# A change to a kernel

A Trainium2 kernel in Tile for eight cores. Each change is traced through the code before it is run; then its result is given, and at the end why.

## The inputs

From the reference program:

~~~python
D_MODEL = 1024
BATCH = 1
SEQ = 256
DEPTH = 1
MOBA_HEADS = 8
MOBA_HEAD_DIM = 64
MOBA_WIDTH = MOBA_HEADS * MOBA_HEAD_DIM
MOBA_BLOCK = 256
MOBA_TOPK = 3
MOBA_Q_CHUNK = 16
ROPE_THETA = 10000.0
GLA_HEADS = 4
GLA_DK = D_MODEL // 4
GLA_DV = D_MODEL // 2
GLA_HEAD_K = GLA_DK // GLA_HEADS
GLA_HEAD_V = GLA_DV // GLA_HEADS
GLA_GATE_RANK = 16
GLA_GATE_NORM = 16.0
GLA_CHUNK = 64
N_BRANCH = 2
RMS_EPS = 1e-6
NEG_INF = -1e30
IN_SPLITS = (
    MOBA_WIDTH, MOBA_WIDTH, MOBA_WIDTH, MOBA_WIDTH,
    GLA_DK, GLA_DK, GLA_DV, GLA_DV,
    GLA_GATE_RANK,
    D_MODEL, D_MODEL,
)
N_IN = sum(IN_SPLITS)
kernel_name = "hybrid_moba_gla_gated_merge"
_drawn_inputs = setup_float32
def setup_float32(seed: int = 0) -> dict:
    key = jax.random.key(0)
    ks = jax.random.split(key, 11)
    nrm = jax.random.normal
    return {
        "x": nrm(ks[0], (BATCH, SEQ, D_MODEL), jnp.float32),
        "norm_in_g": 1.0 + 0.01 * nrm(ks[1], (DEPTH, D_MODEL), jnp.float32),
        "w_in": nrm(ks[2], (DEPTH, D_MODEL, N_IN), jnp.float32) * D_MODEL ** -0.5,
        "b_merge": 0.01 * nrm(ks[3], (DEPTH, N_BRANCH, D_MODEL), jnp.float32),
        "w_gla_fg2": nrm(ks[4], (DEPTH, GLA_GATE_RANK, GLA_DK), jnp.float32) * GLA_GATE_RANK ** -0.5,
        "b_gla_fg": 0.1 * nrm(ks[5], (DEPTH, GLA_DK), jnp.float32),
        "gla_norm_g": 1.0 + 0.01 * nrm(ks[6], (DEPTH, GLA_HEAD_V), jnp.float32),
        "w_proj_a": nrm(ks[7], (DEPTH, MOBA_WIDTH, D_MODEL), jnp.float32) * MOBA_WIDTH ** -0.5,
        "w_proj_b": nrm(ks[8], (DEPTH, GLA_DV, D_MODEL), jnp.float32) * GLA_DV ** -0.5,
        "w_out": nrm(ks[9], (DEPTH, D_MODEL, D_MODEL), jnp.float32) * D_MODEL ** -0.5,
        "norm_f_g": 1.0 + 0.01 * nrm(ks[10], (D_MODEL,), jnp.float32),
    }
def setup_float32(seed=0):
    import zlib
    import numpy as np
    out = dict(_drawn_inputs(seed))
    spreads = {}
    factors = {'norm_in_g': 8.0,
     'b_merge': 43.487,
     'b_gla_fg': 4.095,
     'gla_norm_g': 60.027,
     'norm_f_g': 34.052}
    for name, (base, spread) in spreads.items():
        noise = np.random.default_rng([zlib.crc32(name.encode()), seed]).standard_normal(out[name].shape)
        drawn = base * np.exp(spread * noise) if base else spread * noise
        out[name] = __import__('jax').numpy.asarray(drawn.astype(out[name].dtype))
    for name, factor in factors.items():
        out[name] = (out[name] * factor).astype(out[name].dtype)
    return out
def setup_inputs():
    return {k: jnp.asarray(v).astype(jnp.bfloat16) for k, v in setup_float32(0).items()}
~~~

## The kernel

This version passes the check below.

~~~python
import ml_dtypes
import numpy as np
import concourse.bass as bass
from concourse import mybir
F32 = mybir.dt.float32
BF = mybir.dt.bfloat16
U16 = mybir.dt.uint16
ACT = mybir.ActivationFunctionType
ALU = mybir.AluOpType
AX = mybir.AxisListType
GROUPS = [list(range(8))]
COLS8 = ("core_a", "core_b", "hbm")
HEAD4 = ("core_a", "core_b")
EMAX = 2.0**115
def input_shard_spec():
    return {
        "w_proj_a": (None, None, COLS8),
        "w_proj_b": (None, None, COLS8),
        "w_out": (None, None, COLS8),
        "b_merge": (None, None, COLS8),
        "w_gla_fg2": (None, None, HEAD4),
        "b_gla_fg": (None, HEAD4),
        "gla_norm_g": (None, "hbm"),
        "norm_f_g": (COLS8,),
    }
def _rope_tables():
    half = 32
    inv = 1.0 / (10000.0 ** (np.arange(half, dtype=np.float64) / half))
    ang = np.arange(256, dtype=np.float64)[None, :] * inv[:, None]
    cos, sin = np.cos(ang), np.sin(ang)
    c = np.concatenate([cos, cos], 0)
    s = np.concatenate([sin, -sin], 0)
    return np.stack([c, s], 1).astype(ml_dtypes.bfloat16)
def kernel(tc, ins, outs):
    nc = tc.nc
    x, out = ins["x"][0], outs[0][0]
    rope = nc.inline_tensor(_rope_tables(), name="rope_tab")
    W = ins["w_in"][0].rearrange("(p k) n -> p k n", k=8)
    V, A, G, PE, SP = nc.vector, nc.scalar, nc.gpsimd, nc.tensor, nc.sync
    mm = PE.matmul
    with (
        tc.sbuf_pool(name="sb", bufs=1) as sb,
        tc.psum_pool(name="ps", bufs=8) as pp,
        tc.manual_schedule(),
    ):
        def ps(shape, dt=F32):
            return pp.tile(shape, dt, tag="ps", name="pst")
        def T(shape, dt, name):
            return sb.tile(shape, dt, name=name)
        OAB = [T([128, 8, 256], BF, f"OAB{j}") for j in range(2)]
        M = T([128, 8, 256], BF, "M")
        F = [T([128, 8, 256], BF, f"F{h}") for h in range(2)]
        SQ = T([128, 8, 2], F32, "SQ")
        xt = [T([128, 1024], BF, f"xt{i}") for i in range(2)]
        g_in = T([128, 8], BF, "g_in")
        w_gf = T([128, 8, 32], BF, "w_gf")
        w_gqk = T([128, 8, 128], BF, "w_gqk")
        w_mqk = T([128, 8, 128], BF, "w_mqk")
        w_gv = T([128, 8, 128], BF, "w_gv")
        w_mv = T([128, 8, 64], BF, "w_mv")
        w_gate = T([128, 8, 128], BF, "w_gate")
        w_ga = T([128, 8, 128], BF, "w_ga")
        w_gb = T([128, 8, 128], BF, "w_gb")
        rt = T([128, 2, 256], BF, "rt")
        cst = T([128, 2, 384], BF, "cst")
        wpab = T([128, 8, 128], BF, "wpab")
        wo = T([128, 8, 128], BF, "wo")
        xres = T([128, 2, 128], BF, "xres")
        wfg = T([128, 64], BF, "wfg")
        bfg = T([128, 64], BF, "bfg")
        gng = T([128, 1], BF, "gng")
        bm = T([128, 2], BF, "bm")
        gf = T([128, 128], BF, "gf")
        V.memset(wfg[:], 0.0)
        V.memset(w_gf[:, :, 16:32], 0.0)
        SP.dma_start(out=xt[0][:], in_=x[0:128, :])
        A.dma_start(out=g_in[:], in_=ins["norm_in_g"][0].rearrange("(p k) -> p k", k=8))
        A.dma_start(out=xt[1][:], in_=x[128:256, :])
        A.dma_start(out=bfg[:], in_=ins["b_gla_fg"][0].partition_broadcast(128))
        A.preload_act_table_set("natural_log_exp_and_others")
        pid = SP.partition_id()
        par = pid % 2
        head = pid // 2
        SP.dma_start(out=w_gf[:, :, 0:16], in_=W[:, :, 3584:3600])
        def wload(tile, specs):
            at = 0
            for off, n in specs:
                SP.dma_start(out=tile[:, :, at : at + n], in_=W[:, :, bass.ds(off, n)])
                at += n
        wload(w_gqk, [(head * 64 + 2048, 64), (head * 64 + 2304, 64)])
        wload(w_mqk, [(pid * 64, 64), (pid * 64 + 512, 64)])
        SP.dma_start(out=rt[0:64], in_=rope[:, :, :])
        wload(w_gate, [(pid * 64 + 1536, 64), (pid * 64 + 3072, 64)])
        wload(w_gv, [(pid * 64 + 2560, 64), (head * 128 + 64 - par * 64 + 2560, 64)])
        wload(w_mv, [(pid * 64 + 1024, 64)])
        SP.dma_start(out=gng[64:128, :], in_=ins["gla_norm_g"][0].rearrange("(p o) -> p o", o=1))
        SP.dma_start(out=bm[:], in_=ins["b_merge"][0].rearrange("b p -> p b"))
        wload(w_gb, [(pid * 128 + 4624, 128)])
        wload(w_ga, [(pid * 128 + 3600, 128)])
        SP.dma_start(out=wpab[0:64], in_=ins["w_proj_a"][0].rearrange("(k p) n -> p k n", p=64))
        SP.dma_start(out=wpab[64:128], in_=ins["w_proj_b"][0].rearrange("(k p) n -> p k n", p=64))
        w_out = ins["w_out"][0].rearrange("(k p) n -> p k n", p=128)
        ones = T([128, 128], BF, "ones")
        ident = T([128, 128], BF, "ident")
        onesf = T([128, 128], F32, "onesf")
        perm = T([128, 128], BF, "perm")
        tri = T([128, 128], BF, "tri")
        zero = T([128, 512], BF, "zero")
        V.memset(zero[:], 0.0)
        G.memset(ones[:], 1.0)
        G.affine_select(out=ident[:], in_=ones[:], pattern=[[-1, 128]], compare_op=ALU.is_equal, fill=0.0, base=0, channel_multiplier=1)
        for g in range(4):
            G.dma_start(out=wfg[32 * g : 32 * g + 16, :], in_=ins["w_gla_fg2"][0])
        V.memset(onesf[:], 1.0)
        epsb = T([128, 1], F32, "epsb")
        V.memset(epsb[:], 1e-6)
        qb_ = T([64, 256], BF, "qb_")
        kb_ = T([64, 256], BF, "kb_")
        V.memset(qb_[:], 0.0)
        V.memset(kb_[:], 0.0)
        Ab = [T([128, 128], BF, f"Ab{t}") for t in range(3)]
        for t in (0, 2):
            V.memset(Ab[t][:], 0.0)
        vm = [T([128, 64], BF, f"vm{i}") for i in range(2)]
        def warm(n, w=512):
            t = ps([128, w])
            for _ in range(n):
                mm(t[:], zero[:, 0:128], zero[:, 0:w], start=True, stop=True, skip_group_check=True)
        warm(5)
        pv = perm[:].rearrange("p (b h i) -> p b h i", b=2, h=2)
        iv = ident[:].rearrange("p (b h i) -> p b h i", b=2, h=2)
        G.tensor_copy(pv[:, :, 0, :], iv[:, :, 1, :])
        G.tensor_copy(pv[:, :, 1, :], iv[:, :, 0, :])
        G.affine_select(out=tri[:], in_=zero[:, 0:128], pattern=[[-1, 128]], compare_op=ALU.is_ge, fill=-1e30, base=0, channel_multiplier=1)
        with tc.collective(replica_groups=GROUPS, shared_outs=[OAB[0][0:64], OAB[1][64:128], M[:], F[0][0:64], F[1][64:128], SQ[:]], sems=6) as cc:
            s1, s2, s3, s4, s5, s6 = cc.sems
            sel = G.affine_select
            cq, ck = cst[:, 0], cst[:, 1]
            mid = T([128, 128], BF, "mid")
            upto = cq[:, 256:384]
            past = ck[:, 256:384]
            def blk(ap, side, w):
                return ap.rearrange("p (n h w) -> p n h w", h=2, w=w)[:, :, side, :]
            def tri3(ap, w):
                return ap.rearrange("p (n w) -> p n w", w=w)
            sel(out=upto, in_=ones[:], pattern=[[1, 128]], compare_op=ALU.is_ge, fill=0.0, base=0, channel_multiplier=-1)
            sel(out=tri3(mid[:], 32), in_=tri3(ones[:], 32), pattern=[[32, 4], [0, 32]], compare_op=ALU.is_ge, fill=0.0, base=15, channel_multiplier=-1)
            G.tensor_tensor(cq[:, 0:128], upto, mid[:], ALU.subtract)
            G.tensor_tensor(ck[:, 0:128], mid[:], upto, ALU.subtract)
            sel(out=past, in_=ones[:], pattern=[[-1, 128]], compare_op=ALU.is_ge, fill=0.0, base=-1, channel_multiplier=1)
            for w, at in ((64, 128), (32, 192)):
                n = 64 // w
                sel(out=tri3(cq[:, at : at + 64], w), in_=blk(upto, 1, w), pattern=[[-2 * w, n], [0, w]], compare_op=ALU.is_ge, fill=0.0, base=-w, channel_multiplier=1)
                sel(out=tri3(ck[:, at : at + 64], w), in_=blk(past, 0, w), pattern=[[2 * w, n], [0, w]], compare_op=ALU.is_ge, fill=0.0, base=w - 1, channel_multiplier=-1)
            hT = T([128, 8, 256], BF, "hT")
            G8 = T([128, 8, 128], BF, "G8")
            ssq = T([128, 2], F32, "ssq")
            rstd = T([128, 2], F32, "rstd")
            lnx = T([128, 2], F32, "lnx")
            junk = T([128, 1024], BF, "junk")
            R = T([128, 256], F32, "R")
            dg = T([128, 2, 128], F32, "dg")
            rb = ps([128, 256])
            gfp = [ps([128, 128]) for _ in range(2)]
            V.tensor_copy(G8[:], g_in[:].unsqueeze(2).to_broadcast([128, 8, 128]))
            for i in range(2):
                xv = xt[i][:].rearrange("t (p k) -> t k p", k=8)
                for h in range(2):
                    tp = ps([128, 4, 128], BF)
                    ks = slice(4 * h, 4 * h + 4)
                    for k in range(4):
                        PE.transpose(tp[:, k, :], xv[:, 4 * h + k, :], ident[:])
                    V.tensor_tensor(hT[:, ks, 128 * i : 128 * i + 128], tp[:], G8[:, ks], ALU.mult)
            A.activation(junk[:], xt[0][:], ACT.Square, accum_out=ssq[:, 0:1])
            A.activation(junk[:], xt[1][:], ACT.Square, accum_out=ssq[:, 1:2])
            A.activation(lnx[:], ssq[:], ACT.Ln, bias=epsb[:], scale=1.0 / 1024)
            A.activation(rstd[:], lnx[:], ACT.Exp, scale=-0.5)
            for i in range(2):
                A.mul(dg[:, i, :], ident[:], rstd[:, i : i + 1])
            gfT = [T([128, 128], BF, f"gfT{i}") for i in range(2)]
            zp = [ps([128, 64]) for _ in range(2)]
            z = T([128, 2, 64], F32, "z")
            for i in range(2):
                for k in range(2):
                    for g in range(4):
                        mm(gfp[i][32 * g : 32 * g + 32, :], w_gf[:, 2 * g + k, :], hT[:, 2 * g + k, 128 * i : 128 * i + 128], start=(k == 0), stop=(k == 1), tile_position=(0, 32 * g), skip_group_check=True)
                V.tensor_copy(gfT[i][:], gfp[i][:])
            for i in range(2):
                mm(zp[i][:], gfT[i][:], wfg[:], start=True, stop=True)
                V.scalar_tensor_tensor(z[:, i], zp[i][:], rstd[:, i : i + 1], bfg[:], ALU.mult, ALU.add)
            def projT(w, n, between=None, at=4):
                t = ps([n, 256])
                for k in range(8):
                    if between and k == at:
                        between()
                    mm(t[:], w[:, k, :], hT[:, k, :], start=(k == 0), stop=(k == 7))
                return t
            def projN1(w, n, i, t=None):
                t = t or ps([128, n])
                for k in range(8):
                    mm(t[:], hT[:, k, 128 * i : 128 * i + 128], w[:, k, :], start=(k == 0), stop=(k == 7))
                return t
            gngf = T([128, 1], F32, "gngf")
            bmf = T([128, 2], F32, "bmf")
            gqkp = ps([128, 256])
            def gqkmm(k0, k1):
                for k in range(k0, k1):
                    mm(gqkp[:], w_gqk[:, k, :], hT[:, k, :], start=(k == 0), stop=(k == 7))
            gqkmm(0, 5)
            for i in range(2):
                mm(rb[:, 128 * i : 128 * i + 128], onesf[:], dg[:, i, :], start=True, stop=True)
            gqkmm(5, 8)
            za = T([128, 2, 64], F32, "za")
            L = T([128, 2, 64], BF, "L")
            V.tensor_scalar(za[:], z[:], -80.0, None, ALU.max)
            A.activation(za[:], za[:], ACT.Exp, scale=-1.0)
            V.tensor_scalar(z[:], z[:], 80.0, 0.0, ALU.add, ALU.min)
            V.tensor_copy(R[:], rb[:])
            A.activation(za[:], za[:], ACT.Ln, bias=1.0)
            G.tensor_copy(rt[64:128], rt[0:64])
            V.tensor_tensor(L[:], z[:], za[:], ALU.subtract)
            gqk = T([128, 256], BF, "gqk")
            V.tensor_tensor(gqk[:], gqkp[:], R[:], ALU.mult)
            mqkp = ps([128, 256])
            mqk = T([128, 256], BF, "mqk")
            def mqkmm(k0, k1):
                for k in range(k0, k1):
                    mm(mqkp[:], w_mqk[:, k, :], hT[:, k, :], start=(k == 0), stop=(k == 7))
            mqkmm(0, 8)
            t12 = T([128, 2, 256], BF, "t12")
            El = T([128, 256], BF, "El")
            Ev = T([128, 384], BF, "Ev")
            Dl = ps([128, 256])
            Dv = ps([128, 384])
            sides = [slice(0, 64), slice(64, 128)]
            for i in range(2):
                for a, pr in enumerate(sides):
                    mm(Dl[pr, 128 * i : 128 * i + 128], L[:, i], cst[:, a, 0:128], start=True, stop=True)
            A.activation(El[:], Dl[:], ACT.Exp, scale=1.0 / 16)
            for i in range(2):
                for a, pr in enumerate(sides):
                    o = Dv[pr, 0:256].rearrange("p (l t w) -> p t l w", l=2, t=2)[:, i]
                    mm(o, L[:, i], cst[:, a, 128:256], start=True, stop=True)
            for a, pr in enumerate(sides):
                mm(Dv[pr, 256:384], L[:, 1 - a], cst[:, a, 256:384], start=True, stop=True)
            A.activation(Ev[:], Dv[:], ACT.Exp, scale=1.0 / 16)
            V.tensor_tensor(mqk[:], mqkp[:], R[:], ALU.mult)
            V.tensor_tensor(t12[:], mqk[:].unsqueeze(1).to_broadcast([128, 2, 256]), rt[:], ALU.mult)
            qkp = ps([128, 256])
            qkr = [T([64, 256], BF, f"qkr{s}") for s in range(2)]
            ql = T([64, 256], BF, "ql")
            kl = T([64, 256], BF, "kl")
            V.tensor_scalar(El[:], El[:], EMAX, 1.0 / EMAX, ALU.min, ALU.max)
            def rotary():
                mm(qkp[:], ident[:], t12[:, 0, :], start=True, stop=False)
                mm(qkp[:], perm[:], t12[:, 1, :], start=False, stop=True)
            gtp = projT(w_gate, 128, rotary, 5)
            Sp = [ps([128, 128 + 128 * i]) for i in range(2)]
            for i in range(2):
                mm(Sp[i][:, 128 * i : 128 * i + 128], ident[:], tri[:], start=True, stop=False, skip_group_check=True)
            gvp = [projN1(w_gv, 128, 0)]
            zg = T([128, 256], F32, "zg")
            eg = T([128, 256], F32, "eg")
            Gt = T([128, 256], F32, "Gt")
            A.mul(qkr[0][:], qkp[sides[0], :], 0.125)
            A.copy(qkr[1][:], qkp[sides[1], :])
            qr, kr = qkr
            qa_ = T([64, 128], BF, "qa_")
            ka_ = T([64, 128], BF, "ka_")
            qc_ = T([64, 128], BF, "qc_")
            kc_ = T([64, 128], BF, "kc_")
            def v4(ap, w, side):
                return ap.rearrange("p (n h w) -> p n h w", h=2, w=w)[:, :, side, :]
            def v3(ap, w):
                return ap.rearrange("p (n w) -> p n w", w=w)
            V.tensor_tensor(v4(qb_[:], 64, 1), v3(Ev[0:64, 0:128], 64), v4(gqk[0:64, :], 64, 1), ALU.mult)
            V.tensor_tensor(v4(kb_[:], 64, 0), v3(Ev[64:128, 0:128], 64), v4(gqk[64:128, :], 64, 0), ALU.mult)
            V.tensor_tensor(ql[:], El[0:64, :], gqk[0:64, :], ALU.mult)
            V.tensor_tensor(kl[:], El[64:128, :], gqk[64:128, :], ALU.mult)
            V.tensor_tensor(v3(qc_[:], 32), v3(Ev[0:64, 128:256], 32), v4(gqk[0:64, :], 32, 1), ALU.mult)
            V.tensor_tensor(v3(kc_[:], 32), v3(Ev[64:128, 128:256], 32), v4(gqk[64:128, :], 32, 0), ALU.mult)
            G.tensor_tensor(qa_[:], Ev[0:64, 256:384], gqk[0:64, 128:256], ALU.mult)
            G.tensor_tensor(ka_[:], Ev[64:128, 256:384], gqk[64:128, 0:128], ALU.mult)
            V.tensor_tensor(zg[:], gtp[:], R[:], ALU.mult)
            A.activation(eg[:], zg[:], ACT.Exp, scale=-1.0)
            G.tensor_scalar(gngf[64:128, :], gng[64:128, :], 64e-6**-0.5, None, ALU.mult)
            G.tensor_copy(bmf[:], bm[:])
            for i in range(2):
                for j in range(i + 1):
                    mm(Sp[i][:, 128 * j : 128 * j + 128], qr[:, 128 * i : 128 * i + 128], kr[:, 128 * j : 128 * j + 128], start=False, stop=(j == i), skip_group_check=True)
            Ap = ps([128, 2, 128])
            Ao = ps([128, 128])
            mm(Ao[:], ka_[:], qa_[:], start=True, stop=True)
            mm(Ap[:, 0, :], kb_[:, 0:128], qb_[:, 0:128], start=True, stop=False, skip_group_check=True)
            mm(Ap[:, 1, :], kb_[:, 128:256], qb_[:, 128:256], start=False, stop=False, skip_group_check=True)
            for t in range(2):
                for j in range(2):
                    c = 32 * (2 * t + j)
                    mm(Ap[64 * j : 64 * j + 32, t, 64 * j + 32 : 64 * j + 64], kc_[:, c : c + 32], qc_[:, c : c + 32], start=False, stop=False, skip_group_check=True)
                for j in range(4):
                    c = 32 * (4 * t + j)
                    mm(Ap[32 * j : 32 * j + 32, t, 32 * j : 32 * j + 32], kl[:, c : c + 32], ql[:, c : c + 32], start=False, stop=(t == 1 and j == 3), skip_group_check=True)
            nmx = [T([128, 1], F32, f"nmx{i}") for i in range(2)]
            lsum = [T([128, 1], F32, f"lsum{i}") for i in range(2)]
            rl = [T([128, 1], F32, f"rl{i}") for i in range(2)]
            Pb = [T([128, 128 + 128 * i], BF, f"Pb{i}") for i in range(2)]
            def pexp(i):
                A.activation(Pb[i][:], Sp[i][:], ACT.Exp, bias=nmx[i][:], accum_out=lsum[i][:])
            gvp.append(projN1(w_gv, 128, 1))
            vg = [T([128, 128], BF, f"vg{i}") for i in range(2)]
            def gvout(i):
                V.tensor_scalar(vg[i][:], gvp[i][:], rstd[:, i : i + 1], None, ALU.mult)
            gvout(0)
            V.tensor_scalar(eg[:], eg[:], 2.0**60, None, ALU.min)
            for i in range(2):
                V.tensor_reduce(nmx[i][:], Sp[i][:], AX.X, ALU.max, negate=True)
            A.copy(Ab[1][:], Ao[:])
            A.activation(eg[:], eg[:], ACT.Ln, bias=1.0)
            for t in (0, 2):
                V.copy_predicated(Ab[t][:], upto.bitcast(U16), Ap[:, t // 2, :])
            pexp(0)
            A.activation(eg[:], eg[:], ACT.Exp, scale=-1.0)
            pexp(1)
            gvout(1)
            G.tensor_tensor(Gt[:], zg[:], eg[:], ALU.mult)
            obp = [ps([128, 128]) for _ in range(2)]
            sq = [T([128, 128], BF, f"sq{i}") for i in range(2)]
            mm(obp[0][:], vg[0][:], Ab[0][:], start=True, stop=True)
            mm(obp[1][:], vg[0][:], Ab[1][:], start=True, stop=False)
            mm(obp[1][:], vg[1][:], Ab[2][:], start=False, stop=True)
            for i in range(2):
                A.activation(sq[i][:], obp[i][:], ACT.Square)
            def pnorm(j):
                V.reciprocal(rl[j][:], lsum[j][:])
                V.tensor_scalar(Pb[j][:], Pb[j][:], rl[j][:], None, ALU.mult)
            pnorm(0)
            pnorm(1)
            zz = [T([128, 256], F32, f"zz{j}") for j in range(2)]
            def sig(j):
                V.tensor_tensor(zz[j][:], gp[j][:], R[:], ALU.mult)
                A.activation(zz[j][:], zz[j][:], ACT.Sigmoid, bias=bmf[:, j : j + 1])
            PT = T([128, 384], BF, "PT")
            lno = [T([128, 128], F32, f"lno{i}") for i in range(2)]
            ro = [T([128, 128], F32, f"ro{i}") for i in range(2)]
            obg = [T([128, 128], F32, f"obg{i}") for i in range(2)]
            oa = T([64, 256], BF, "oa")
            ob = T([128, 256], BF, "ob")
            hi = sides[1]
            mvp = [ps([128, 64]) for _ in range(2)]
            ssp = [ps([128, 128]) for _ in range(2)]
            gp = [None, ps([128, 256])]
            PTp = ps([128, 384], BF)
            oap = ps([64, 256])
            def gb(k0, k1):
                for k in range(k0, k1):
                    mm(gp[1][:], w_gb[:, k, :], hT[:, k, :], start=(k == 0), stop=(k == 7))
            def vmout(i):
                A.mul(vm[i][:], mvp[i][:], rstd[:, i : i + 1])
            projN1(w_mv, 64, 0, mvp[0])
            vmout(0)
            for i in range(2):
                gb(i, i + 1)
                mm(ssp[i][:], ones[:], sq[i][:], start=True, stop=True)
                A.activation(lno[i][hi], ssp[i][hi], ACT.Ln, bias=1.0, scale=1.0 / (128 * 64e-6))
            for j in range(3):
                PE.transpose(PTp[:, 128 * j : 128 * j + 128], (Pb[0][:] if j == 0 else Pb[1][:, 128 * j - 128 : 128 * j]), ident[:])
            projN1(w_mv, 64, 1, mvp[1])
            gb(2, 6)
            for i in range(2):
                A.activation(ro[i][hi], lno[i][hi], ACT.Exp, scale=-0.5)
                V.scalar_tensor_tensor(obg[i][hi], obp[i][0:64, :], gngf[hi], Gt[hi, 128 * i : 128 * i + 128], ALU.mult, ALU.mult)
            vmout(1)
            V.tensor_copy(PT[:], PTp[:])
            for i in range(2):
                V.tensor_tensor(ob[hi, 128 * i : 128 * i + 128], obg[i][hi], ro[i][hi], ALU.mult)
            mm(oap[:], vm[0][:], PT[:, 0:256], start=True, stop=False, skip_group_check=True)
            mm(oap[:, 128:256], vm[1][:], PT[:, 256:384], start=False, stop=True, skip_group_check=True)
            gb(6, 8)
            V.tensor_tensor(oa[:], oap[:], Gt[0:64, :], ALU.mult)
            gp[0] = projT(w_ga, 128)
            A.preload_act_table_set("sigmoid_and_others")
            mg = T([128, 256], BF, "mg")
            fin = T([128, 256], BF, "fin")
            sqf = T([128, 2], F32, "sqf")
            inc2 = cc.remote_dma_broadcast_einops(OAB[1][64:128], ob[64:128, :], remote_sem=s2, repeat="R p t -> S p R t")
            inc1 = cc.remote_dma_broadcast_einops(OAB[0][0:64], oa[:], remote_sem=s1, repeat="R p t -> S p R t")
            for t in (xres[:, 0, 0:1], gf[:, 0:1], wo[:, 0, 0:1]):
                V.memset(t, 0.0)
            SP.dma_start(out=xres[:], in_=x.rearrange("(a p) d -> p a d", p=128)[:, :, bass.ds(pid * 128, 128)])
            SP.dma_start(out=gf[:], in_=ins["norm_f_g"][:].partition_broadcast(128))
            SP.dma_start(out=wo[:], in_=w_out)
            sig(1)
            sig(0)
            A.preload_act_table_set("natural_log_exp_and_others")
            ym = [[T([128, 128], BF, f"ym{j}{i}") for i in range(2)] for j in range(2)]
            for j in (1, 0):
                pr = sides[j]
                cc.wait_inc((s1, s2)[j], (inc1, inc2)[j], acquire=[OAB[j][pr]])
                for i in range(2):
                    tk = slice(128 * i, 128 * i + 128)
                    yp = ps([128, 128])
                    for r in range(8):
                        mm(yp[:], wpab[pr, r, :], OAB[j][pr, r, tk], start=(r == 0), stop=(r == 7))
                    V.tensor_tensor(ym[j][i][:], yp[:], zz[j][:, tk], ALU.mult)
            for i in range(2):
                V.tensor_tensor(mg[:, 128 * i : 128 * i + 128], ym[0][i][:], ym[1][i][:], ALU.add)
            inc3 = cc.remote_dma_broadcast_einops(M[:], mg[:], remote_sem=s3, repeat="R p t -> S p R t")
            cc.wait_inc(s3, inc3, acquire=[M[:]])
            warm(7)
            op = [ps([128, 128]) for _ in range(2)]
            for i in range(2):
                mm(op[i][:], ident[:], xres[:, i], start=True, stop=False)
            for i in range(2):
                for r in range(8):
                    mm(op[i][:], M[:, r, 128 * i : 128 * i + 128], wo[:, r, :], start=False, stop=(r == 7))
                A.activation(junk[:, 0:128], op[i][:], ACT.Square, accum_out=sqf[:, i : i + 1])
                V.tensor_tensor(fin[:, 128 * i : 128 * i + 128], op[i][:], gf[:], ALU.mult)
            inc5 = cc.remote_dma_broadcast_einops(SQ[:], sqf[:], remote_sem=s5, repeat="R p t -> S p R t")
            inc4 = [
                cc.remote_dma_broadcast_einops(F[h][sides[h]], fin[sides[h]], remote_sem=(s4, s6)[h], repeat="R p t -> S p R t")
                for h in range(2)
            ]
            cc.wait_inc(s5, inc5, acquire=[SQ[:]])
            tot = T([128, 2], F32, "tot")
            lnf = T([128, 2], F32, "lnf")
            rf = T([128, 2], F32, "rf")
            V.tensor_reduce(tot[:], SQ[:].rearrange("p r i -> p i r"), AX.X, ALU.add)
            A.activation(lnf[:], tot[:], ACT.Ln, bias=epsb[:], scale=1.0 / 1024)
            A.activation(rf[:], lnf[:], ACT.Exp, scale=-0.5)
            for h, pr in enumerate(sides):
                cc.wait_inc((s4, s6)[h], inc4[h], acquire=[F[h][pr]])
                yo = [T([128, 1024], BF, f"yo{h}{i}") for i in range(2)]
                for i, r0, eng in ((1, 4, A), (0, 0, V), (0, 4, V), (1, 0, V)):
                    src = F[h][pr, r0 : r0 + 4, 128 * i : 128 * i + 128]
                    dst = yo[i][pr, 128 * r0 : 128 * r0 + 512].rearrange("p (r d) -> p r d", r=4)
                    if eng is V:
                        V.tensor_scalar(dst, src, rf[pr, i : i + 1], None, ALU.mult)
                    else:
                        A.mul(dst, src, rf[pr, i : i + 1])
                    if eng is V and (i, r0) != (0, 0):
                        t0 = 128 * i + 64 * h
                        (SP if i else G).dma_start(out=out[t0 : t0 + 64, :], in_=yo[i][pr, :])
~~~

## The check

Each version is built for the chip and then run in the instruction-level simulator with its race detector on. The run must end, and the outputs must be finite and agree with the reference within bounds. A version can fail by a data race, a semaphore race, a deadlock, NaN or inf, wrong values, a read of memory that it has not written, or a refusal by the build. The simulator fills memory that was never written with NaN and refuses most reads of bytes that still belong to an earlier tile. Tile gives a tile its slot at its first write; tiles of one tag take their slots in the order in which the code first writes them, while other ready work may be reordered; a deadlock over slots is found when the kernel is built.

## Change 1, to the kernel above

~~~diff
--- before.py
+++ after.py
@@ -74,14 +74,13 @@
         V.memset(wfg[:], 0.0)
         V.memset(w_gf[:, :, 16:32], 0.0)
         SP.dma_start(out=xt[0][:], in_=x[0:128, :])
-        A.dma_start(out=g_in[:], in_=ins["norm_in_g"][0].rearrange("(p k) -> p k", k=8))
+        G.dma_start(out=g_in[:], in_=ins["norm_in_g"][0].rearrange("(p k) -> p k", k=8))
         A.dma_start(out=xt[1][:], in_=x[128:256, :])
-        A.dma_start(out=bfg[:], in_=ins["b_gla_fg"][0].partition_broadcast(128))
+        A.dma_start(out=w_gf[:, :, 0:16], in_=W[:, :, 3584:3600])
         A.preload_act_table_set("natural_log_exp_and_others")
         pid = SP.partition_id()
         par = pid % 2
         head = pid // 2
-        SP.dma_start(out=w_gf[:, :, 0:16], in_=W[:, :, 3584:3600])
         def wload(tile, specs):
             at = 0
             for off, n in specs:
@@ -93,8 +92,6 @@
         wload(w_gate, [(pid * 64 + 1536, 64), (pid * 64 + 3072, 64)])
         wload(w_gv, [(pid * 64 + 2560, 64), (head * 128 + 64 - par * 64 + 2560, 64)])
         wload(w_mv, [(pid * 64 + 1024, 64)])
-        SP.dma_start(out=gng[64:128, :], in_=ins["gla_norm_g"][0].rearrange("(p o) -> p o", o=1))
-        SP.dma_start(out=bm[:], in_=ins["b_merge"][0].rearrange("b p -> p b"))
         wload(w_gb, [(pid * 128 + 4624, 128)])
         wload(w_ga, [(pid * 128 + 3600, 128)])
         SP.dma_start(out=wpab[0:64], in_=ins["w_proj_a"][0].rearrange("(k p) n -> p k n", p=64))
@@ -111,6 +108,7 @@
         G.affine_select(out=ident[:], in_=ones[:], pattern=[[-1, 128]], compare_op=ALU.is_equal, fill=0.0, base=0, channel_multiplier=1)
         for g in range(4):
             G.dma_start(out=wfg[32 * g : 32 * g + 16, :], in_=ins["w_gla_fg2"][0])
+        G.dma_start(out=bfg[:], in_=ins["b_gla_fg"][0].partition_broadcast(128))
         V.memset(onesf[:], 1.0)
         epsb = T([128, 1], F32, "epsb")
         V.memset(epsb[:], 1e-6)
@@ -258,7 +256,6 @@
             Sp = [ps([128, 128 + 128 * i]) for i in range(2)]
             for i in range(2):
                 mm(Sp[i][:, 128 * i : 128 * i + 128], ident[:], tri[:], start=True, stop=False, skip_group_check=True)
-            gvp = [projN1(w_gv, 128, 0)]
             zg = T([128, 256], F32, "zg")
             eg = T([128, 256], F32, "eg")
             Gt = T([128, 256], F32, "Gt")
@@ -282,12 +279,8 @@
             G.tensor_tensor(qa_[:], Ev[0:64, 256:384], gqk[0:64, 128:256], ALU.mult)
             G.tensor_tensor(ka_[:], Ev[64:128, 256:384], gqk[64:128, 0:128], ALU.mult)
             V.tensor_tensor(zg[:], gtp[:], R[:], ALU.mult)
-            A.activation(eg[:], zg[:], ACT.Exp, scale=-1.0)
-            G.tensor_scalar(gngf[64:128, :], gng[64:128, :], 64e-6**-0.5, None, ALU.mult)
-            G.tensor_copy(bmf[:], bm[:])
-            for i in range(2):
-                for j in range(i + 1):
-                    mm(Sp[i][:, 128 * j : 128 * j + 128], qr[:, 128 * i : 128 * i + 128], kr[:, 128 * j : 128 * j + 128], start=False, stop=(j == i), skip_group_check=True)
+            G.dma_start(out=gng[64:128, :], in_=ins["gla_norm_g"][0].rearrange("(p o) -> p o", o=1))
+            G.dma_start(out=bm[:], in_=ins["b_merge"][0].rearrange("b p -> p b"))
             Ap = ps([128, 2, 128])
             Ao = ps([128, 128])
             mm(Ao[:], ka_[:], qa_[:], start=True, stop=True)
@@ -300,41 +293,46 @@
                 for j in range(4):
                     c = 32 * (4 * t + j)
                     mm(Ap[32 * j : 32 * j + 32, t, 32 * j : 32 * j + 32], kl[:, c : c + 32], ql[:, c : c + 32], start=False, stop=(t == 1 and j == 3), skip_group_check=True)
+            for i in range(2):
+                for j in range(i + 1):
+                    mm(Sp[i][:, 128 * j : 128 * j + 128], qr[:, 128 * i : 128 * i + 128], kr[:, 128 * j : 128 * j + 128], start=False, stop=(j == i), skip_group_check=True)
             nmx = [T([128, 1], F32, f"nmx{i}") for i in range(2)]
             lsum = [T([128, 1], F32, f"lsum{i}") for i in range(2)]
             rl = [T([128, 1], F32, f"rl{i}") for i in range(2)]
             Pb = [T([128, 128 + 128 * i], BF, f"Pb{i}") for i in range(2)]
             def pexp(i):
                 A.activation(Pb[i][:], Sp[i][:], ACT.Exp, bias=nmx[i][:], accum_out=lsum[i][:])
-            gvp.append(projN1(w_gv, 128, 1))
+            gvp = [projN1(w_gv, 128, i) for i in range(2)]
             vg = [T([128, 128], BF, f"vg{i}") for i in range(2)]
             def gvout(i):
                 V.tensor_scalar(vg[i][:], gvp[i][:], rstd[:, i : i + 1], None, ALU.mult)
-            gvout(0)
-            V.tensor_scalar(eg[:], eg[:], 2.0**60, None, ALU.min)
+            A.copy(Ab[1][:], Ao[:])
+            A.activation(eg[:], zg[:], ACT.Exp, scale=-1.0)
             for i in range(2):
                 V.tensor_reduce(nmx[i][:], Sp[i][:], AX.X, ALU.max, negate=True)
-            A.copy(Ab[1][:], Ao[:])
-            A.activation(eg[:], eg[:], ACT.Ln, bias=1.0)
+                pexp(i)
+            G.tensor_scalar(eg[:], eg[:], 2.0**60, None, ALU.min)
+            G.tensor_scalar(gngf[64:128, :], gng[64:128, :], 64e-6**-0.5, None, ALU.mult)
+            G.tensor_copy(bmf[:], bm[:])
             for t in (0, 2):
                 V.copy_predicated(Ab[t][:], upto.bitcast(U16), Ap[:, t // 2, :])
-            pexp(0)
-            A.activation(eg[:], eg[:], ACT.Exp, scale=-1.0)
-            pexp(1)
-            gvout(1)
-            G.tensor_tensor(Gt[:], zg[:], eg[:], ALU.mult)
+            for i in range(2):
+                gvout(i)
+            A.activation(eg[:], eg[:], ACT.Ln, bias=1.0)
             obp = [ps([128, 128]) for _ in range(2)]
             sq = [T([128, 128], BF, f"sq{i}") for i in range(2)]
             mm(obp[0][:], vg[0][:], Ab[0][:], start=True, stop=True)
             mm(obp[1][:], vg[0][:], Ab[1][:], start=True, stop=False)
             mm(obp[1][:], vg[1][:], Ab[2][:], start=False, stop=True)
-            for i in range(2):
-                A.activation(sq[i][:], obp[i][:], ACT.Square)
+            A.activation(sq[0][:], obp[0][:], ACT.Square)
+            A.activation(eg[:], eg[:], ACT.Exp, scale=-1.0)
+            A.activation(sq[1][:], obp[1][:], ACT.Square)
             def pnorm(j):
                 V.reciprocal(rl[j][:], lsum[j][:])
                 V.tensor_scalar(Pb[j][:], Pb[j][:], rl[j][:], None, ALU.mult)
             pnorm(0)
             pnorm(1)
+            V.tensor_tensor(Gt[:], zg[:], eg[:], ALU.mult)
             zz = [T([128, 256], F32, f"zz{j}") for j in range(2)]
             def sig(j):
                 V.tensor_tensor(zz[j][:], gp[j][:], R[:], ALU.mult)
@@ -356,16 +354,15 @@
                     mm(gp[1][:], w_gb[:, k, :], hT[:, k, :], start=(k == 0), stop=(k == 7))
             def vmout(i):
                 A.mul(vm[i][:], mvp[i][:], rstd[:, i : i + 1])
-            projN1(w_mv, 64, 0, mvp[0])
-            vmout(0)
-            for i in range(2):
-                gb(i, i + 1)
+            for i in range(2):
+                projN1(w_mv, 64, i, mvp[i])
                 mm(ssp[i][:], ones[:], sq[i][:], start=True, stop=True)
                 A.activation(lno[i][hi], ssp[i][hi], ACT.Ln, bias=1.0, scale=1.0 / (128 * 64e-6))
+                if i == 0:
+                    vmout(0)
             for j in range(3):
                 PE.transpose(PTp[:, 128 * j : 128 * j + 128], (Pb[0][:] if j == 0 else Pb[1][:, 128 * j - 128 : 128 * j]), ident[:])
-            projN1(w_mv, 64, 1, mvp[1])
-            gb(2, 6)
+            gb(0, 4)
             for i in range(2):
                 A.activation(ro[i][hi], lno[i][hi], ACT.Exp, scale=-0.5)
                 V.scalar_tensor_tensor(obg[i][hi], obp[i][0:64, :], gngf[hi], Gt[hi, 128 * i : 128 * i + 128], ALU.mult, ALU.mult)
@@ -375,7 +372,7 @@
                 V.tensor_tensor(ob[hi, 128 * i : 128 * i + 128], obg[i][hi], ro[i][hi], ALU.mult)
             mm(oap[:], vm[0][:], PT[:, 0:256], start=True, stop=False, skip_group_check=True)
             mm(oap[:, 128:256], vm[1][:], PT[:, 256:384], start=False, stop=True, skip_group_check=True)
-            gb(6, 8)
+            gb(4, 8)
             V.tensor_tensor(oa[:], oap[:], Gt[0:64, :], ALU.mult)
             gp[0] = projT(w_ga, 128)
             A.preload_act_table_set("sigmoid_and_others")
~~~

### Trace

1. The hunks in order.
 - h1: the `g_in` load moves from A's queue to G's. `w_gf[:, :, 0:16]` moves from SP to A. `bfg` leaves A.
 - h2: the `gng` and `bm` loads leave SP.
 - h3: the `bfg` load goes to G after the four `wfg` loads.
 - h4: the early `projN1(w_gv, 128, 0)` is removed (PSUM tag `ps`).
 - h5: the first `eg` exp, `gngf`, `bmf` and the Sp score matmuls leave; the `gng` and `bm` loads arrive on G.
 - h6: the score matmuls follow Ap and Ao; both gvp follow them; `eg` min goes to G; pexp, gvout, sq and the `eg` steps are reordered; `Gt` moves from G to V.
 - h7, h8: mvp, ssp and gp[1] are reordered; `gb` splits as (0,4),(4,8).

2. h1: does each moved load still precede its reader? `g_in` is read by `V.tensor_copy(G8[:], g_in[:]...)`, traced later. `w_gf` is read first by the gfp matmuls; its memset covers columns 16:32 and the DMA 0:16, so the two writers are disjoint and together fill all 32 columns. The A-issued source slice `3584:3600` uses no partition id, so it needs no SP register. Tile places the DMA semaphores. These are plain copies without cast, legal on either path by the Trainium skill's DMA page.

3. h2, h3, h5: are the three late loads before their readers? `bfg` is loaded before the collective block and read by the `z` instruction. `gng[64:128]` is now written just before Ap, and `G.tensor_scalar(gngf[64:128, :], gng[64:128, :]...)` stands after it in h6. `bm` is likewise loaded before `G.tensor_copy(bmf[:], bm[:])`. The shard sizes match: 128/2 = 64 values for `gng`, 1024/8 = 128 by 2 for `bm`. The transposed `bm` pattern gives 256 two-byte runs, inefficient but few. Both moved loads close.

4. h4 to h8, slot order. Counting first writes: 1 warm; 2-5 tp; 6-7 gfp; 8-9 zp; 10 gqkp; 11 rb; 12 mqkp; 13 Dl; 14 Dv; 15 gtp; 16 qkp (inside `rotary`); 17-18 Sp; then new: 19 Ao, 20 Ap, 21-22 gvp, 23-24 obp, 25 mvp0, 26 ssp0, 27 mvp1, 28 ssp1, 29 PTp, 30 gp[1], 31 oap, 32 gp[0]. With eight banks, tile n is sure of a bank once every tile up to n-8 is released.

5. Can PE wait for a slot whose release needs later PE work?
 - 19 and 20 follow rb and mqkp, released by `R` and `mqk`. 21 and 22 follow Dl and Dv, released by the `El` and `Ev` exps.
 - 23 and 24 follow gtp (released by `zg`) and qkp (by the two A copies).
 - 25 and 26 follow Sp0 and Sp1, released by pexp(0) and pexp(1), whose inputs are the earlier score matmuls and V's reductions.
 - 27 follows Ao (`A.copy(Ab[1][:], Ao[:])`); 28 follows Ap (copy_predicated, t=2).
 - 29 and 30 follow gvp0 and gvp1, released by gvout.
 - 31 follows obp0, released by sq[0] and obg[0]; 32 follows obp1, released by sq[1] and obg[1].
 obg needs `Gt` and `gngf`, neither of which needs oap. Every release depends on earlier PE instructions only.

6. Cross-engine order as a cycle test.
 - A: qkr copies, Ab[1], exp eg, pexp0, pexp1, Ln eg, sq0, exp eg, sq1, lno0, vm0, lno1, ro0, ro1, vm1.
 - V: zg, reduce0, reduce1, copy_predicated twice, gvout twice, pnorm twice, Gt, obg0, obg1, PT, ob.
 - G: qa_, ka_, two loads, min eg, gngf, bmf.
 Ln eg waits for G's min, which waits for A's first exp: earlier. `Gt` waits for the second exp, which stands behind sq0; sq0 waits for obp0, whose operands come from gvout and Ab, both ahead of Gt on V. PTp needs Pb after pnorm, also ahead of Gt. PE's ssp1 needs sq1, which needs obp1. No edge points backward.

7. Accumulation: do the later score matmuls still add to the mask? `mm(Sp[i][:, 128*i : ...], ident, tri, start=True, stop=False)` clears its bank and sets bits in the mask columns; for i=1, j=0 columns 0:128 have clear bits and are overwritten; j=1 adds onto the mask. The Trainium skill's PSUM page gives the zero region as one bank by the quadrants written, so the Ap and Ao starts between them, in other banks, do not disturb Sp. gp[1] now runs k=0..3, then 4..7, with start at 0 and stop at 7: eight terms once each. oap between the halves lies in another bank.

8. Could A and V meet in one PSUM bank? reduce0 and pexp0 are joined by `nmx`. Sq[1] reads obp1 while V may reach obg[1], which has no data edge from sq[1]: `Gt` waits only for the exp ahead of sq1. Tile serializes same-bank accesses of two engines, so obg[1], traced later, waits. This closes.

9. `eg` and `Gt` values: chain order is exp, min, Ln, exp, then the product, unchanged arithmetic; G's min and V's product touch SBUF only. A finite exp above 2^60 would be clipped at 2^60 before Ln, as in the earlier chain. All eg accesses are in place and tracked by Tile. A later reader of Gt is obg and `oa`, both after the product.

10. h7 readers: vmout(0) follows projN1 0 and vmout(1) is still later than mvp1; lno[0] and lno[1] precede ro. `pexp` writes `lsum` before pnorm. Table sets: Square, Exp and Ln stay ahead of the sigmoid preload. No new SBUF tile is added.

11. Weighing: no fault was met. The riskiest access is V's obg[1] beside A's sq[1] on obp1, closed by Tile's bank tracking; next is the changed PSUM slot order, closed by the releases in step 5. The forecast is that this version passes.

Verdict before the run: it passes the check (chance of passing: 88 in 100).

### Result

The version passed the check.

## Why change 1 passed

A near version read memory that it had not written, or went out of bounds:

~~~text
concourse.bass_interp.WorkerFailure: Worker process crashed during simulation: 1 (exit code 1), 2 (exit code 1), 3 (exit code 1), 4 (exit code 1), 5 (exit code 1), 6 (exit code 1), 7 (exit code 1), 8 (exit code 1)
Worker 1 raised RuntimeError: Attempt to read data for sbuf tensor gng_126 (id: 30) accessed memory that's uninitialized
(The other workers' errors are in this exception's `raised`, and on stderr.)
~~~

From that version to this one:

~~~diff
--- before.py
+++ after.py
@@ -280,16 +280,6 @@
             G.tensor_tensor(ka_[:], Ev[64:128, 256:384], gqk[64:128, 0:128], ALU.mult)
             V.tensor_tensor(zg[:], gtp[:], R[:], ALU.mult)
-            G.tensor_scalar(gngf[64:128, :], gng[64:128, :], 64e-6**-0.5, None, ALU.mult)
-            G.tensor_copy(bmf[:], bm[:])
-            for i in range(2):
-                for j in range(i + 1):
-                    mm(Sp[i][:, 128 * j : 128 * j + 128], qr[:, 128 * i : 128 * i + 128], kr[:, 128 * j : 128 * j + 128], start=False, stop=(j == i), skip_group_check=True)
             G.dma_start(out=gng[64:128, :], in_=ins["gla_norm_g"][0].rearrange("(p o) -> p o", o=1))
             G.dma_start(out=bm[:], in_=ins["b_merge"][0].rearrange("b p -> p b"))
-            G.tensor_scalar(gngf[64:128, :], gng[64:128, :], 64e-6**-0.5, None, ALU.mult)
-            G.tensor_copy(bmf[:], bm[:])
-            for i in range(2):
-                for j in range(i + 1):
-                    mm(Sp[i][:, 128 * j : 128 * j + 128], qr[:, 128 * i : 128 * i + 128], kr[:, 128 * j : 128 * j + 128], start=False, stop=(j == i), skip_group_check=True)
             Ap = ps([128, 2, 128])
             Ao = ps([128, 128])
@@ -304,4 +294,7 @@
                     c = 32 * (4 * t + j)
                     mm(Ap[32 * j : 32 * j + 32, t, 32 * j : 32 * j + 32], kl[:, c : c + 32], ql[:, c : c + 32], start=False, stop=(t == 1 and j == 3), skip_group_check=True)
+            for i in range(2):
+                for j in range(i + 1):
+                    mm(Sp[i][:, 128 * j : 128 * j + 128], qr[:, 128 * i : 128 * i + 128], kr[:, 128 * j : 128 * j + 128], start=False, stop=(j == i), skip_group_check=True)
             nmx = [T([128, 1], F32, f"nmx{i}") for i in range(2)]
             lsum = [T([128, 1], F32, f"lsum{i}") for i in range(2)]
@@ -320,4 +313,6 @@
                 pexp(i)
             G.tensor_scalar(eg[:], eg[:], 2.0**60, None, ALU.min)
+            G.tensor_scalar(gngf[64:128, :], gng[64:128, :], 64e-6**-0.5, None, ALU.mult)
+            G.tensor_copy(bmf[:], bm[:])
             for t in (0, 2):
                 V.copy_predicated(Ab[t][:], upto.bitcast(U16), Ap[:, t // 2, :])
~~~

The easiest place to break was the move of the `gng` and `bm` loads off SP, where they ran early, to the middle of the body on G. `gng` and `bm` have no memset, so the DMA is the only writer, and each read must be traced after it.

In the passing version `G.dma_start(out=gng[64:128, :], ...)` and `G.dma_start(out=bm[:], ...)` stand after the `zg` product, and the only `G.tensor_scalar(gngf[64:128, :], gng[64:128, :], ...)` and `G.tensor_copy(bmf[:], bm[:])` stand later, after the `eg` min. Tile derives the dependency from that order and makes the reads wait for the loads.

The near version had the same reads once before the two loads and again after them. At the first read no write of `gng` had been traced, so there was nothing to wait for, and the simulator stopped on `sbuf tensor gng_126`, "uninitialized". The repeated read after the load could not help. `bm` had the same early read, but the message names only `gng`. The near version also issued the score matmuls twice, which no run got far enough to show. The rule comes from the code's trace order and the message.

On a chip. No chip run of this version is shown, and a pass in the simulator leaves that open.

The trace in hindsight. The forecast was right. Step 3 decided it: it quotes the `gngf` read after the `gng` load, and the near version's message confirms that this order matters. Recounted, the order in step 4 stands: `gqkmm(0, 5)` writes gqkp before rb is written, `rotary` runs at k=5, so gtp is written before qkp, and `mm(Ao[:], ...)` precedes `mm(Ap[:, 0, :], ...)`. Step 9's "All eg accesses are in place" is too wide, since the first exp reads `zg` and the product writes `Gt`; nothing turns on it, because Tile tracks those accesses too. No step that the verdict rests on is false. The pass bears out the conclusion of step 5, that no slot deadlock arises, since a deadlock over slots is found when the kernel is built. Nothing shown says that the simulator checks for same-bank accesses, so step 8 rests on Tile's bank tracking.

To carry over. When a load is moved later in a Tile kernel, list every read of its tile and check that each is written after the load in the code; where the load is the tile's only writer, a leftover early read has no writer to wait for, even if the same read is repeated afterwards.
